# A change to a kernel

A Trainium2 kernel in raw Bass. Each change is traced through the code before it is run; then its result is given, and at the end why.

## The inputs

From the reference program:

~~~python
D_MODEL = 1024
BATCH = 1
SEQ = 256
DEPTH = 2
CTX_LEN = 256
GRID_W = 64
N_HEADS = 16
HEAD_DIM = D_MODEL // N_HEADS
D_FF = 2816
N_MIXERS = 2
NA_KH_MAX = 8
NA_KW = 16
NA_QC = 16
NA_KBW = 2 * NA_KW
CONV_W = 3
ROPE_BASE = 10000.0
N_MOD = 9
N_NA_LAYERS = (DEPTH + N_MIXERS - 1) // N_MIXERS
N_CONV_LAYERS = DEPTH // N_MIXERS
DN_ALPHA = (2.0 * DEPTH) ** 0.25
DN_BETA = (8.0 * DEPTH) ** -0.25
LN_EPS = 1e-6
N_META = 16
CHUNK = 128
PAD = CHUNK
ROPE_THETA = 10000.0
EPS = 1e-6
LB_FLOOR = 1e-30
RET_HEADS = 4
RET_DK = 128
RET_DV = 256
HG_HEADS = 8
HG_DK = 128
HG_DV = 128
DA_HEADS = 8
DA_DH = 64
DA_DV = 2 * DA_DH
N_BRANCH = 3
BRANCH_WIDTH = 1024
Q_BLOCK = 128
MASK_VALUE = -1e30
RET_QK_W = RET_HEADS * RET_DK
RET_V_W = RET_HEADS * RET_DV
HG_K_W = HG_HEADS * HG_DK
HG_V_W = HG_HEADS * HG_DV
DA_QK_W = DA_HEADS * 2 * DA_DH
DA_V_W = DA_HEADS * DA_DV
IN_WIDTH = sum(IN_SPLITS)
F32 = jnp.float32
_drawn_inputs = setup_inputs
def setup_inputs(seed=0):
    out = dict(first_inputs(seed))
    for name, value in second_inputs(seed + 1).items():
        if name != "x":
            out[name + "_2"] = value
    return out
def setup_inputs(seed=0):
    import zlib
    import numpy as np
    out = dict(_drawn_inputs(seed))
    spreads = {}
    factors = {'na_rpb': 26.951,
     'hg_lb_2': 13.119,
     'da_subln_g_2': 4.827,
     'norm_ffn_g_2': 2.842,
     'ffn_conv_b_2': 5.51,
     'norm_final_g_2': 8.114}
    for name, (base, spread) in spreads.items():
        noise = np.random.default_rng([zlib.crc32(name.encode()), seed]).standard_normal(out[name].shape)
        drawn = base * np.exp(spread * noise) if base else spread * noise
        out[name] = jnp.asarray(drawn.astype(out[name].dtype))
    for name, factor in factors.items():
        out[name] = (out[name] * factor).astype(out[name].dtype)
    return out
~~~

## The kernel

This version passes the check below. Parts that the changes do not touch are left out, as marked.

~~~python
from contextlib import ExitStack
import math
import numpy as np
import concourse.bass as bass
from concourse import mybir
F32 = mybir.dt.float32
F32R = mybir.dt.float32r
I32 = mybir.dt.int32
ALU = mybir.AluOpType
ACT = mybir.ActivationFunctionType
AX = mybir.AxisListType
P = 128
D = 1024
KT = D // P
F = 2816
FT = F // P
SEQ = 256
# ... lines 18 to 20 left out
T2 = N_META + SEQ
# ... lines 22 to 32 left out
GRID_W, GRID_H = 64, SEQ // 64
RH = 4
HH = 8
DH = 8
# ... lines 37 to 39 left out
TURN = 4
CHUNKS = ((0, 128), (128, 128), (256, 16))
# ... lines 42 to 94 left out
    for n, (t0, w) in enumerate(CHUNKS):
# ... lines 96 to 110 left out
def gemm_steps(w):
    steps = []
    def add(name, units, src, layer=0, t0=0, T=SEQ, kch=SHALLOW, unroll=False):
        steps.append(dict(name=name, units=units, src=src, layer=layer, t0=t0, T=T, kch=kch, unroll=unroll))
    def plain(ap, col0=0):
        v = ap.rearrange("(k p) n -> p k n", p=P)
        def src(u, k0, nk):
# ... lines 118 to 121 left out
    def paired(ap, first, second):
        v = ap.rearrange("(k p) n -> p k n", p=P)
        def src(u, k0, nk):
# ... lines 125 to 127 left out
    for layer in range(DEPTH):
        for r in range(3):
            T = T1 if (layer, r) == (0, 0) else SEQ
            if r != 1:
                half = 0 if r == 0 else 1
# ... lines 133 to 147 left out
    for layer in range(DEPTH):
# ... lines 149 to 173 left out
    U, S = 0, 0
# ... lines 175 to 186 left out
RPB_W = 128
def two_block_kernel(nc, w, tokens, meta, cols_d, const1_d, const2_d, rpb_d, rpb_skew, out_d):
    steps, n_chunks = gemm_steps(w)
    ctx = ExitStack()
    with ctx:
        def sem(name):
            return ctx.enter_context(nc.semaphore(name))
        base = 16512
        arena = nc.sbuf_usable_end - 64
        class Region:
            def __init__(self, at):
                self.at = at
            def take(self, name, shape, dt=F32):
                off = (self.at + 31) // 32 * 32
                size = 4 * int(np.prod(shape[1:]))
                self.at = off + size
                assert self.at <= arena, (name, self.at, arena)
                return nc.alloc_sbuf_tensor_at(name, shape, dt, offset=off)
        R = Region(base)
# ... lines 206 to 213 left out
        ones = R.take("ones", [P, P])
# ... lines 215 to 217 left out
        RS = R.take("RS", [P, 2, T1])
        epsc = R.take("epsc", [P, 2])
        dst = R.take("dst", [P, 4, 4])
        common_end = R.at
        A = Region(common_end)
# ... lines 223 to 250 left out
        NQ = A4.take("NQ", [P, KT, SEQ])
        NK = A4.take("NK", [P, KT, T1])
# ... lines 253 to 264 left out
        A5.at = max(A5.at, e1_end)
        con2 = Region(arena // 32 * 32 - 4 * NC2 - 32).take("con2", [P, NC2])
        B = Region(common_end)
        H = B.take("H", [P, KT, T2])
        NHh = B.take("NHh", [P, KT, T2], F32R)
        nhl_at = B.at
        NHl = B.take("NHl", [P, KT, T2], F32R)
        SQ = Region(nhl_at).take("SQ", [P, KT, T2])
        b_inner = B.at
        Y = B.take("Y", [P, KT, T2])
        oh_at = B.at
        OH = B.take("OH", [P, KT, T2], F32R)
# ... lines 277 to 285 stand in the diff
        assert B.at <= arena - 4 * NC2 - 96
        QB = Region(oh_at).take("QB", [P, KT, T2])
        QB1 = Region(x_at).take("QB1", [P, KT, T2])
        DEC = Region(x_at).take("DEC", [P, 3 * RH, T2])
# ... lines 290 to 296 stand in the diff
        G2L = B2.take("G2L", [P, FT, T2], F32R)
        CB = B2.take("CB", [P, 4, T2])
        SG2 = B2.take("SG2", [P, 4, T2])
        assert B2.at <= arena - 4 * NC2 - 96
        TN = Region(b_inner).take("TN", [P, KT, T2])
        PS = ctx.enter_context(nc.psum_tensor("PS", [P, 8, PW], F32))
# ... lines 303 to 314 left out
        s_free = sem("units_evacuated")
# ... lines 316 to 330 left out
        s_var = sem("square_sums")
# ... lines 332 to 401 left out
        def bc(ap, n):
            return bass.AP(ap.tensor, ap.offset, [ap.ap[0], [0, n], *ap.ap[1:]])
        def sm(name, c=0):
            names = ("ag", "ag_", "gate", "gate_", "xg", "xb", "ab", "ab_", "lbm0", "lbm1", "olb0", "olb1",
                     "sub", "lam", "t0", "t1", "t2", "t3")
            at = names.index(name + "_" * c) * KT
            return small[:, at:at + KT]
# ... lines 409 to 413 left out
        def bank(p, j, n=1):
# ... lines 415 to 421 left out
        def ones_sum(dst, src, n):
            for k in range(n):
                last = nc.tensor.matmul(dst, ones[:], src[:, k, :], start=(k == 0), stop=(k == n - 1))
            return last
# ... lines 426 to 458 left out
        s_rope2 = sem("roped")
# ... lines 460 to 462 left out
        s_rd = sem("ret_scores_decayed")
# ... lines 464 to 480 left out
        s_hf = sem("hg_forget_pairs")
        s_hr = sem("hg_right_exponents")
# ... lines 483 to 489 stand in the diff
        s_ot = sem("head_gated")
        s_oth = sem("head_high")
        s_tail_low = sem("head_low")
# ... lines 493 to 502 left out
        s_rxl = sem("rms_low_halves")
        s_meta = sem("meta_loaded")
# ... lines 505 to 562 stand in the diff
            if n:
                pe.wait_ge(s_vc, 3 * (3 * s["layer"] + s["values"]) + n)
            else:
                pe.wait_ge(s_free, s["U0"] + 2)
            for f in range(KT):
                last = nc.tensor.transpose(PS[0:wd, 4 + f // 4, (f % 4) * P:(f % 4 + 1) * P],
                                           src[:, f, t0:t0 + wd], ident)
            last.then_inc(s_vt, 1)
        def values_act(act, s, n):
            t0, wd = CHUNKS[n]
            act.wait_ge(s_vt, 3 * (3 * s["layer"] + s["values"]) + n + 1)
            nc.scalar.copy(VT[0:wd, n, :].rearrange("p (a t) -> p a t", a=2), PS[0:wd, 4:6, :]).then_inc(s_vc, 1)
        def rope_first(s):
            return 24 * s["layer"] + (8 if s["at"] == 7168 else 0)
        def rope_pe(pe, s, tiles, freed):
            first = rope_first(s)
            rot = cc("rot_d" if s["at"] == 7168 else "rot_r", P)
            pe.wait_ge(s_free, freed)
            for u in tiles:
                if first + u >= 2:
                    pe.wait_ge(s_rope1, first + u - 1)
                nc.tensor.matmul(PS[:, 6 + u % 2, 0:T2], rot, MI[:, u, :], start=True, stop=True).then_inc(s_rot, 1)
        def rope_dve(dve, s, tiles):
            first = rope_first(s)
            sin = cc("sin_d" if s["at"] == 7168 else "sin_r")
            for u in tiles:
# ... lines 589 to 600 stand in the diff
            for u in range(n):
                pool.wait_ge(s_rot, first + u + 1)
                nc.gpsimd.tensor_tensor(MI[:, u, :], MI[:, u, :], cos, ALU.mult).then_inc(s_ropec, 1)
        def ret_pe(pe, layer, U_end, early):
            pe.wait_ge(s_free, U_end + 2)
            u0, hh0 = 3 * RH * layer, tail_first(layer, 0)
            pe.wait_ge(s_rope2, 24 * layer + 8)
            pe.wait_ge(s_vc, 3 * (3 * layer + 1))
            for u in range(3 * RH):
                h, n = divmod(u, 3)
                t0, wd = CHUNKS[n]
                if u >= 4:
# ... lines 613 to 666 stand in the diff
                    dve.wait_ge(s_rs, u0 + 3 * h + n + 1)
                    nc.vector.scalar_tensor_tensor(ret_scores(h, n)[0:wd, t0:T2],
# ... lines 669 to 686 stand in the diff
            nc.tensor.matmul(PS[:, 6, 0:2], ones[:], sm("t0")[:, 0:2], start=True, stop=True).then_inc(s_lams, 1)
        def lambda_act(act, layer):
            act.wait_ge(s_lams, layer + 1)
            nc.scalar.activation(sm("t1")[:, 0:2], PS[:, 6, 0:2], ACT.Exp).then_inc(s_lame, 1)
        def lambda_products(layer):
            lp = COLS["lam"] + 4 * layer
            nc.vector.tensor_tensor(sm("t0")[:, 0:2], cols[:, lp:lp + 4:2], cols[:, lp + 1:lp + 4:2],
# ... lines 694 to 699 left out
            link(nc.vector.tensor_scalar(sm("sub")[:, 0:1], col("subln", layer), 1.0 - lambda_init, None, ALU.mult))
        def da_pe(pe, s, U_end, early):
            layer = s["layer"]
            pe.wait_ge(s_free, U_end + 2)
            u0, hh0 = DU * layer, tail_first(layer, 2)
            rope_pe(pe, s, (14, 15), U_end + 2)
            pe.wait_ge(s_vc, 3 * (3 * layer + 3))
            for t in range(DU + 7):
                if t < DU:
                    h, n = divmod(t, 3)
                    t0, wd = CHUNKS[n]
                    if t >= 2:
                        pe.wait_ge(s_dm, u0 + t - 1)
                    if n == 0:
                        pe.wait_ge(s_rope2, 24 * layer + 17 + h)
                    for m in range(2):
                        r = slice(64 * m, 64 * m + 64)
                        last = nc.tensor.matmul(PS[0:wd, 2 * (t % 2) + m, 0:t0 + wd], MI[r, h, t0:t0 + wd],
                                                MI[r, 8 + h, 0:t0 + wd], start=True, stop=True)
                    last.then_inc(s_ds, 1)
                if 6 <= t < DU + 6:
                    u = t - 6
                    h, n = divmod(u, 3)
# ... lines 723 to 732 stand in the diff
                        last.then_inc(s_o, 1)
                    if n != 2:
                        last.then_inc(s_dp, 1)
                if 4 <= t < DU + 4:
# ... lines 737 to 739 left out
                    pe.wait_ge(s_dw, u0 + u + 1)
                    if u:
                        pe.wait_ge(s_dc, u0 + u)
                    for c in range(n + 1):
                        k0, kw = CHUNKS[c]
                        last = nc.tensor.transpose(PS[0:kw, 4, c * P:c * P + wd], MG[0:wd, u % 2, k0:k0 + kw],
                                                   con1[0:wd, 0:wd])
# ... lines 747 to 759 stand in the diff
                    t0, wd = CHUNKS[n]
                    act.wait_ge(s_dt, u0 + u + 1)
                    if u >= 2:
                        hu, nu = divmod(u - 2, 3)
                        if nu == 2:
                            act.wait_ge(s_o, hh0 + hu + 1)
                        else:
                            act.wait_ge(s_dp, 2 * (DH * layer + hu) + nu + 1)
# ... lines 768 to 774 left out
                if 2 <= t < DU + 2:
                    u = t - 2
                    h, n = divmod(u, 3)
                    t0, wd = CHUNKS[n]
                    act.wait_ge(s_dx, u0 + u + 1)
                    for m in range(2):
                        e = MJ[0:wd, 2 * (u % 4) + m, 0:t0 + wd]
# ... lines 782 to 807 stand in the diff
                    t0, wd = CHUNKS[n]
                    dve.wait_ge(s_de, u0 + u + 1)
                    st = dst[0:wd, u % 4, :]
                    link(nc.vector.reciprocal(st[:, 2:4], st[:, 2:4]))
                    if u >= 2:
                        dve.wait_ge(s_dt, u0 + u - 1)
# ... lines 814 to 818 left out
                if 1 <= t <= DU:
# ... lines 820 to 822 left out
                    dve.wait_ge(s_ds, u0 + u + 1)
                    b = 2 * (u % 2)
                    c = 2 * (u % 4)
                    s = MJ[0:wd, c:c + 2, 0:t0 + wd]
                    if u >= 4:
                        dve.wait_ge(s_dw, u0 + u - 3)
                    mask = bc(con2[0:wd, C2["dmask"] + n * T2:C2["dmask"] + n * T2 + t0 + wd], 2)
                    nc.vector.scalar_tensor_tensor(s, PS[0:wd, b:b + 2, 0:t0 + wd], 64 ** -0.5, mask,
# ... lines 831 to 840 stand in the diff
                    early_split(1)
            early_gate(0)
# ... lines 843 to 848 stand in the diff
        ST = flat(CBT)[:, 0:2 * D].rearrange("p (n f) -> p n f", n=2)
        LEVEL_PE = 1 + 2 * NL
# ... lines 851 to 893 left out
        def hg_pe(pe, layer, U_end, early):
            pe.wait_ge(s_free, U_end + 2)
# ... lines 896 to 900 left out
            hg_scores(K_, Q_).then_inc(s_ht, 1)
# ... lines 902 to 915 left out
            for n in range(2):
                pe.wait_ge(s_ha, a + HA_KT + n + 1)
                for h in range(HH):
                    f = slice(h * P, (h + 1) * P)
                    last = nc.tensor.matmul(PS[:, 4 * (1 - n) + h // 4, (h % 4) * P:(h % 4 + 1) * P],
                                            KDT[:, n, f], VT[:, n, f], start=True, stop=True)
# ... lines 922 to 951 stand in the diff
        HA_LEVEL = 1
        HA_KT = HA_LEVEL + NL + 2
        HAC = HA_KT + 2
        HPO = 2 + NL
        def hg_logs(act, layer):
            act.wait_ge(s_hf, 4 * (layer + 1))
            nc.scalar.activation(EX[:], EX[:], ACT.Ln)
            nc.scalar.activation(CBT, CBT, ACT.Ln).then_inc(s_ha, 1)
        def level_exps(act, layer, n):
# ... lines 961 to 964 left out
            nc.scalar.activation(e, e, ACT.Exp).then_inc(s_ha, 1)
        def hg_act(act, layer, early_split, early_gate):
# ... lines 967 to 972 left out
            nc.scalar.activation(sm("t0"), CBT[:, :, 2 * P - 1], ACT.Exp).then_inc(s_ha, 1)
            act.wait_ge(s_hd, d + HD_END + 1)
            nc.scalar.activation(EX[:, :, 0:2 * P], EX[:, :, 0:2 * P], ACT.Exp).then_inc(s_ha, 1)
            for n in range(2):
                act.wait_ge(s_ht, t + LEVEL_PE + n + 1)
                nc.scalar.copy(KDT[:, n, :].rearrange("p (a t) -> p a t", a=2),
                               PS[:, 2 * n:2 * n + 2, :]).then_inc(s_ha, 1)
            early_gate(1)
# ... lines 981 to 1010 stand in the diff
            left_exponents(pool, layer, 0)
        def left_exponents(pool, layer, n):
# ... lines 1013 to 1020 left out
            nc.gpsimd.tensor_tensor(left, ref, cl, ALU.subtract).then_inc(s_hp, 1)
        def hg_pool(pool, layer):
# ... lines 1023 to 1027 left out
            nc.gpsimd.tensor_tensor(Q_, Q_, MJ[:], ALU.mult).then_inc(s_hp, 1)
# ... lines 1029 to 1080 left out
        def hg_dve(dve, link, layer, early_split, early_gate):
# ... lines 1082 to 1096 left out
            def pick_level(n, c):
# ... lines 1098 to 1104 left out
                for t0, wd, src in parts:
                    src = src.rearrange("p a (h t) -> p (a h) t", t=wd)
# ... lines 1107 to 1110 left out
            def end_exponents():
# ... lines 1112 to 1115 left out
                nc.vector.tensor_tensor(e2, ref, c2, ALU.subtract).then_inc(s_hd, 1)
# ... lines 1117 to 1132 left out
            nc.vector.tensor_tensor(k2, k2, EX[:, :, 0:2 * P], ALU.mult).then_inc(s_hd, 1)
# ... lines 1134 to 1136 left out
            nc.vector.tensor_copy(ST[:, 0, :].rearrange("p (a t) -> p a t", a=2), PS[:, 4:6, :]).then_inc(s_hd, 1)
            dve.wait_ge(s_hd, d + HD_END + 3)
            dve.wait_ge(s_ht, t + LEVEL_PE + 4)
            for h in range(HH):
                f = slice(h * P, (h + 1) * P)
                last = nc.vector.scalar_tensor_tensor(ST[:, 1, f], ST[:, 0, f], sm("t0")[:, h:h + 1],
                                                      PS[:, h // 4, (h % 4) * P:(h % 4 + 1) * P],
                                                      ALU.mult, ALU.add)
            last.then_inc(s_hd, 1)
            early_gate(1)
# ... lines 1147 to 1168 stand in the diff
            pe.wait_ge(s_mod, ADA // TURN)
            for n in range(4):
                if n >= 2:
# ... lines 1172 to 1176 left out
            for u in range(2 * KT):
                if u >= 2:
                    pe.wait_ge(s_nr1, u - 1)
                src = NQ if u < KT else NK
# ... lines 1181 to 1243 left out
        def na_dve(dve, link):
            a0, a1 = col("hg_lb", 0, KT), col("hg_lb", KT, KT)
            link(nc.vector.tensor_tensor(sm("t0"), a0, a1, ALU.max))
# ... lines 1247 to 1252 left out
            sin = con1[:, C1["sin"]:C1["sin"] + SEQ]
# ... lines 1254 to 1309 left out
        def rms_act(act, m):
            act.wait_ge(s_rsum, m + 1)
            nc.scalar.activation(RS[:, 0, 0:T2], PS[:, VAR_BANK, 0:T2], ACT.Ln, bias=epsc[:, 0:1],
                                 scale=1.0 / D).then_inc(s_rln, 1)
# ... lines 1314 to 1380 left out
        def _(pe):
# ... lines 1382 to 1384 left out
            def ada_part(n, c):
                t, x = divmod(n, TURN)
                if n < ADA_FIRST:
                    src = raw0[:, 4 * n + c]
                    if c == 0:
                        pe.wait_ge(s_raw0[n], 128)
                else:
                    A = 4 * (n - ADA_FIRST) + c
                    src = parts_at[part_slot[A]]
# ... lines 1394 to 1419 left out
            def early_chunk(s, x):
# ... lines 1421 to 1423 left out
                if c == 0:
                    pe.wait_ge(s_free, s["U0"] + u + (2 if s["n"] == 1 else 1))
# ... lines 1426 to 1431 left out
                        last = nc.tensor.matmul(PS[:, b + j, 0:T2], wl, xh, start=False, stop=(c == 1 and k == 3))
                last.then_inc(s_chunk, 1)
            for n_step, s in enumerate(steps):
# ... lines 1435 to 1442 stand in the diff
                    mh, ml = (XH, XL) if (s["layer"] == 0 and s["r"] == 1) else (GH, GL)
                elif name in ("store", "gate", "forget", "mgate", "conv"):
                    mh, ml = NHh, NHl
                elif name == "branch":
                    mh, ml = OH, OL
                elif name == "add":
                    mh, ml = (NHh, NHl) if len(s["kch"]) == 2 else (G2H, G2L)
                def rows_ready(u, c, k_end):
                    if not rolled(s) and u:
# ... lines 1452 to 1457 stand in the diff
                        pe.wait_ge(s_hl, s["hid0"] + 2 - FT + k_end)
                    if name == "add" and len(s["kch"]) == 2:
# ... lines 1460 to 1462 left out
                def gemm_unit(u, p, S, slot0):
                    kch = s["kch"]
                    for c, (k0, nk) in enumerate(kch):
                        pe.wait_ge(s_low, S + c + 5)
                        rows_ready(u, c, k0 + nk)
                        if c == 0:
                            pe.wait_ge(s_free, s["U0"] + u + 1)
# ... lines 1470 to 1483 left out
                def sum_pair(v):
                    pe.wait_ge(s_acc, 5 * (norms + 1))
                    nc.tensor.matmul(PS[:, SUM_BANK, 0:T], ones[:], row_acc(T), start=True, stop=False)
                    pe.wait_ge(s_free, s["U0"] + v + 3)
                    return ones_pair(SUM_BANK, X, T, v)
                U_end, nch = s["U0"] + s["units"], len(s["kch"])
# ... lines 1490 to 1508 left out
                if s.get("norm"):
                    sum_pair(3).then_inc(s_sum, 1)
                    if norms == 0:
                        pe.wait_ge(s_mod, sum(U is None or U + 1 < U_end for U in turn_unit))
# ... lines 1513 to 1524 left out
                if name == "v":
                    na_pe(pe, U_end)
# ... lines 1527 to 1533 stand in the diff
            def split_high(S, slot, nk):
                act.wait_ge(s_raw[slot], 8 * (S - slot) + 32)
                act.wait_ge(s_chunk, S + 1)
                nc.scalar.copy(high[:, slot, 0:nk, :], raw[:, slot, 0:nk, :]).then_inc(s_high, 1)
            def split_x_high(m):
                for k in range(0, KT, 2):
                    act.wait_ge(s_modd, KT * m + k + 2)
                    T = T1 if m < 2 else SEQ
                    nc.scalar.copy(XH[:, k:k + 2, 0:T], TQ[:, k:k + 2, 0:T]).then_inc(s_xh, 1)
            def residual_rows(m, T):
                for k in range(KT):
                    dst = X[:, k, 0:T] if m < 5 else H[:, k, N_META:T2]
                    nc.scalar.activation(dst, TC[:, k, 0:T], ACT.Identity, bias=sm("xb")[:, k:k + 1],
                                         scale=sm("xg")[:, k:k + 1]).then_inc(s_res, 1)
# ... lines 1548 to 1562 left out
            for n_step, s in enumerate(steps):
                name, T = s["name"], s["T"]
                def epilogue(u, p):
# ... lines 1566 to 1572 left out
                    elif name == "cgate":
                        act.wait_ge(s_chunk, done)
                        act.wait_ge(s_free, U + 1)
                        nc.scalar.copy(SG[:, p:p + 1, 0:T], bank(p, 0)[:, :, 0:T]).then_inc(s_act, 1)
# ... lines 1577 to 1581 left out
                    elif name == "forget":
                        act.wait_ge(s_chunk, done)
                        ps = bank(p, 0, 2)[:, :, 0:T]
                        nc.scalar.activation(MI[:, bass.ds(8 + 2 * u, 2), :], ps, ACT.Sigmoid).then_inc(s_act, 1)
                        nc.scalar.activation(MI[:, bass.ds(16 + 2 * u, 2), :], ps, ACT.Sigmoid,
                                             scale=-1.0).then_inc(s_act, 1)
                    elif name == "conv":
# ... lines 1589 to 1591 left out
                        for j in range(2):
                            ft = FT * j + u
                            nc.scalar.activation(CB[:, 2 * p + j:2 * p + j + 1, :], bank(p, j)[:, :, 0:T], ACT.Identity,
                                                 bias=col("conv_b", s["layer"] * 2 * FT + ft),
                                                 scale=col("conv_w", (3 * s["layer"] + 2) * 2 * FT + ft)
# ... lines 1597 to 1622 left out
                if name == "gate" and s["tile"] == 16:
# ... lines 1624 to 1636 left out
                if name == "gate" and s["tile"] == 32:
                    level_exps(act, s["layer"], 0)
                if s.get("norm"):
# ... lines 1640 to 1645 left out
                    nc.scalar.activation(RS[:, 0, 0:T], PS[:, VAR_BANK, 0:T], ACT.Ln, bias=epsc[:, 0:1],
                                         scale=1.0 / D).then_inc(s_ln, 1)
# ... lines 1648 to 1680 left out
        def _(dve):
            chain = [0]
            def link(ins):
                chain[0] += 1
                ins.then_inc(s_chain, 1)
                dve.wait_ge(s_chain, chain[0])
# ... lines 1687 to 1699 left out
            def columns(m):
                layer, r = divmod(m, 3)
                ng = (layer * 3 + r - 1) if m else None
                for c in range(2 if m < 2 else 1):
                    shift, scale, _ = vectors(m, c)
# ... lines 1705 to 1713 left out
                    link(nc.vector.tensor_scalar(sm("gate", c), vectors(m, c)[2], 0.5 if m % 3 != 1 else 1.0, None,
                                                 ALU.mult))
# ... lines 1716 to 1748 left out
            def ada_modulation(t):
# ... lines 1750 to 1752 left out
                bias = col("ada_b", 4 * TURN * t, 4 * TURN).rearrange("p (x j) -> p x j", j=4)
# ... lines 1754 to 1895 left out
                if name == "gate" and s["tile"] == 32:
# ... lines 1897 to 1912 left out
                if name == "gate" and s["tile"] == 32:
# ... lines 1914 to 1958 left out
        def _(pool):
# ... lines 1960 to 2002 left out
            for s in steps:
                U_end = s["U0"] + s["units"]
# ... lines 2005 to 2018 left out
                if s["name"] == "res" and s["layer"] == 0 and s["r"] == 0:
# ... lines 2020 to 2022 left out
                    for j in range(6):
                        pool.wait_ge(s_free, U_end + 3 + j)
                        for rp in range(2):
                            src = bass.AP(rpb_skew.tensor, (1 - rp + j) * RPB_W + GRID_W - 1,
# ... lines 2027 to 2074 left out
~~~

## The check

Each version is built for the chip and then run in the instruction-level simulator with its race detector on. The run must end, and the outputs must be finite and agree with the reference within bounds. A version can fail by a data race, a semaphore race, a deadlock, NaN or inf, wrong values, a read of memory that it has not written, or a refusal by the build. The simulator fills memory that was never written with NaN and refuses most reads of bytes that still belong to an earlier tile.

## Change 1, to the kernel above

~~~diff
--- before.py
+++ after.py
@@ -277,9 +277,7 @@
         ol_at = B.at
         OL = B.take("OL", [P, KT, T2], F32R)
         VT = B.take("VT", [P, 3, D])
-        sx_at = B.at
-        SX = B.take("SX", [P, 2, 2, T2])
-        SY = B.take("SY", [P, 2, 2, T2])
+        EX = B.take("EX", [P, KT, T2])
         MI = B.take("MI", [P, 24, T2])
         MJ = B.take("MJ", [P, 8, T2])
         MG = B.take("MG", [P, 8, T2])
@@ -290,7 +288,6 @@
         GR1 = Region(x_at + 4 * KT * T2).take("GR1", [P, 6, T2])
         GR2 = Region(con1_at + 4 * P).take("GR2", [P, 2, T2])
         GR = Region(x_at).take("GR", [P, KT, T2])
-        EX = Region(sx_at).take("EX", [P, KT, T2])
         AM = Region(ol_at).take("AM", [P, KT, T2])
         B2 = Region(b_inner)
         G2H = B2.take("G2H", [P, FT, T2], F32R)
@@ -483,7 +480,9 @@
         s_hq = sem("hg_operands")
         s_hk = sem("hg_scores_picked")
         s_o = sem("head_out")
+        s_oev = sem("head_gated_out")
         s_osq = sem("head_squared")
+        s_osum = sem("head_sum_copied")
         s_oms = sem("head_square_sum")
         s_oln = sem("head_log")
         s_ord = sem("head_rdev")
@@ -505,58 +504,56 @@
         ident = con1[:, 0:P]
         def tail_first(layer, n):
             return layer * 16 + (0, 4, 8)[n]
-        def tail_count(layer, n):
-            return layer * 16 + (4, 8, 16)[n]
+        def evac_first(layer, n):
+            return 8 * layer + (0, 4)[n]
+        def pair_first(layer, n):
+            return 12 * layer + 4 * n
+        def half_first(layer, n):
+            return 6 * layer + 2 * n
         def cc(name, w=T2, at=0):
             return con2[:, C2[name] + at:C2[name] + at + w]
-        def out_bank(n, h):
-            return (2, 4, 0)[h % 3] if n == 0 else 5 + h % 2
-        def tail_act_square(act, n, hh, h):
-            ne = 2 if n == 0 else 1
-            act.wait_ge(s_o, hh + 1)
-            if hh >= 2:
-                act.wait_ge(s_oms, hh - 1)
-            b = out_bank(n, h)
-            nc.scalar.activation(SX[:, hh % 2, 0:ne, :], PS[:, b:b + ne, 0:T2], ACT.Square).then_inc(s_osq, 1)
-        def tail_pe(pe, n, hh, h):
-            ne = 2 if n == 0 else 1
-            pe.wait_ge(s_osq, hh + 1)
-            if hh >= 1:
-                pe.wait_ge(s_oln, hh)
-            ones_sum(PS[:, 7, 0:T2], SX[:, hh % 2], ne).then_inc(s_oms, 1)
-        def tail_act_rdev(act, n, hh, h):
-            act.wait_ge(s_oms, hh + 1)
-            if hh >= 2:
-                act.wait_ge(s_ot, hh - 1)
-            rs = RS[:, hh % 2, 0:T2]
-            nc.scalar.activation(rs, PS[:, 7, 0:T2], ACT.Ln, bias=epsc[:, 0:1],
+        def ret_out_bank(h):
+            return (2, 4, 0, 6)[h]
+        def hg_out_bank(v):
+            return 2 * v
+        def head_rdev(n, half):
+            if n == 0:
+                return MJ[:, 2 * half:2 * half + 2, :]
+            return (MJ[:, 0:8, :] if n == 1 else MI[:, 16:24, :])[:, 4 * half:4 * half + 4, :]
+        def pair_rdev(n, v):
+            if n == 0:
+                return bc(MJ[:, v, :], 2)
+            return (MJ[:, 0:8, :] if n == 1 else MI[:, 16:24, :])[:, 2 * v:2 * v + 2, :]
+        def tail_logs(act, layer, n, half):
+            if n == 2:
+                act.wait_ge(s_osum, DH * layer + 4 * half + 4)
+                src = head_rdev(2, half)
+            else:
+                act.wait_ge(s_oms, tail_first(layer, n) + 2 * half + 2)
+                b, w_ = ((2, 0)[half], 2) if n == 0 else (4 * half, 4)
+                src = PS[:, b:b + w_, 0:T2]
+            nc.scalar.activation(head_rdev(n, half), src, ACT.Ln, bias=epsc[:, 0:1],
                                  scale=1.0 / (256 if n == 0 else 128)).then_inc(s_oln, 1)
-            act.wait_ge(s_oln, hh + 1)
+        def tail_exps(act, layer, n, half):
+            act.wait_ge(s_oln, half_first(layer, n) + half + 1)
+            rs = head_rdev(n, half)
             nc.scalar.activation(rs, rs, ACT.Exp, scale=-0.5).then_inc(s_ord, 1)
-        def tail_act_high(act, n, hh, h):
-            ne = 2 if n == 0 else 1
-            act.wait_ge(s_ot, hh + 1)
-            nc.scalar.copy(OH[:, h * ne:(h + 1) * ne, :], SY[:, hh % 2, 0:ne, :]).then_inc(s_oth, 1)
-        def tail_dve_gate(dve, link, n, hh, h):
-            ne = 2 if n == 0 else 1
-            b = out_bank(n, h)
-            dve.wait_ge(s_ord, hh + 1)
-            if h >= 2:
-                dve.wait_ge(s_tail_low, hh - 1)
-            rs, sy = RS[:, hh % 2, 0:T2], SY[:, hh % 2, 0:ne, :]
+        def tail_high(act, layer, n, v):
+            act.wait_ge(s_ot, pair_first(layer, n) + v + 1)
+            nc.scalar.copy(OH[:, 2 * v:2 * v + 2, :], EX[:, 2 * v:2 * v + 2, :]).then_inc(s_oth, 1)
+        def tail_scale(dve, layer, n, v):
+            dve.wait_ge(s_ord, half_first(layer, n) + v // 2 + 1)
+            y = EX[:, 2 * v:2 * v + 2, :]
             if n == 2:
-                nc.vector.scalar_tensor_tensor(sy[:, 0, :], PS[:, b, 0:T2], sm("sub")[:, 0:1], rs,
+                nc.vector.scalar_tensor_tensor(y, y, sm("sub")[:, 0:1], pair_rdev(2, v),
                                                ALU.mult, ALU.mult).then_inc(s_ot, 1)
             else:
-                link(nc.vector.tensor_tensor(sy, PS[:, b:b + ne, 0:T2], bc(rs, ne), ALU.mult))
-                gate = MI[:, 16 + 2 * h:18 + 2 * h, :] if n == 0 else MG[:, h:h + 1, :]
-                nc.vector.tensor_tensor(sy, sy, gate, ALU.mult).then_inc(s_ot, 1)
-        def tail_dve_low(dve, n, hh, h):
-            ne = 2 if n == 0 else 1
-            sy = SY[:, hh % 2, 0:ne, :]
-            dve.wait_ge(s_oth, hh + 1)
-            t = slice(h * ne, (h + 1) * ne)
-            nc.vector.tensor_tensor(OL[:, t, :], sy, OH[:, t, :].bitcast(F32), ALU.subtract).then_inc(s_tail_low, 1)
+                nc.vector.tensor_tensor(y, y, pair_rdev(n, v), ALU.mult).then_inc(s_ot, 1)
+        def tail_low(dve, layer, n, v):
+            dve.wait_ge(s_oth, pair_first(layer, n) + v + 1)
+            t = slice(2 * v, 2 * v + 2)
+            nc.vector.tensor_tensor(OL[:, t, :], EX[:, t, :], OH[:, t, :].bitcast(F32),
+                                    ALU.subtract).then_inc(s_tail_low, 1)
         def values_pe(pe, s, n):
             t0, wd = CHUNKS[n]
             src = (MI[:, 8:16, :], MJ, MI[:, 16:24, :])[s["values"]]
@@ -589,12 +586,12 @@
                 dve.wait_ge(s_rot, first + u + 1)
                 if u >= 2:
                     dve.wait_ge(s_rope2, first + u - 1)
-                nc.vector.tensor_tensor(SX[:, u % 2, 0, :], PS[:, 6 + u % 2, 0:T2], sin,
+                nc.vector.tensor_tensor(EX[:, u % 2, :], PS[:, 6 + u % 2, 0:T2], sin,
                                         ALU.mult).then_inc(s_rope1, 1)
             for u in tiles:
                 dve.wait_ge(s_rope1, first + u + 1)
                 dve.wait_ge(s_ropec, first + u + 1)
-                nc.vector.tensor_tensor(MI[:, u, :], MI[:, u, :], SX[:, u % 2, 0, :], ALU.add).then_inc(s_rope2, 1)
+                nc.vector.tensor_tensor(MI[:, u, :], MI[:, u, :], EX[:, u % 2, :], ALU.add).then_inc(s_rope2, 1)
         def rope_pool(pool, s, n):
             first = rope_first(s)
             cos = cc("cos_d" if s["at"] == 7168 else "cos_r")
@@ -613,54 +610,61 @@
                     pe.wait_ge(s_rd, u0 + u - 3)
                 nc.tensor.matmul(PS[0:wd, ret_bank(u), 0:T2 - t0], MI[:, 4 + h, t0:t0 + wd], MI[:, h, t0:T2],
                                  start=True, stop=True).then_inc(s_rs, 1)
+            ev0 = evac_first(layer, 0)
+            def square_sum(h):
+                pe.wait_ge(s_osq, hh0 + h + 1)
+                pe.wait_ge(s_oev, ev0 + (1 if h < 2 else h + 1))
+                ones_sum(PS[:, (2, 3, 0, 1)[h], 0:T2], MI[:, 8 + 2 * h:10 + 2 * h, :], 2).then_inc(s_oms, 1)
             for h in range(RH):
                 pe.wait_ge(s_rd, u0 + 3 * (h if h < 2 else RH - 1) + 3)
-                if h >= 3:
-                    pe.wait_ge(s_ot, hh0 + h - 2)
                 for e in range(2):
                     for n, (t0, wd) in enumerate(CHUNKS):
-                        last = nc.tensor.matmul(PS[:, out_bank(0, h) + e, t0:T2],
+                        last = nc.tensor.matmul(PS[:, ret_out_bank(h) + e, t0:T2],
                                                 VT[0:wd, n, h * 256 + e * P:h * 256 + (e + 1) * P],
                                                 ret_scores(h, n)[0:wd, t0:T2], start=(n == 0), stop=(n == 2))
                 last.then_inc(s_o, 1)
                 if h:
-                    if h == 1:
-                        pe.wait_ge(s_rd, u0 + 3 * RH)
-                    tail_pe(pe, 0, hh0 + h - 1, h - 1)
-            pe.wait_ge(s_ot, hh0 + 2)
+                    square_sum(h - 1)
             early(0)
-            tail_pe(pe, 0, hh0 + RH - 1, RH - 1)
+            square_sum(RH - 1)
             early(1)
-            pe.wait_ge(s_oln, hh0 + RH)
+            pe.wait_ge(s_oev, ev0 + RH)
+            pe.wait_ge(s_osq, hh0 + RH)
             early(2)
             early(3)
+            pe.wait_ge(s_oln, half_first(layer, 0) + 2)
         def ret_bank(u):
             return (0, 1, 6, 7)[u % 4]
         def ret_scores(h, n):
             return (MJ if h < 2 else MG)[:, 3 * (h % 2) + n, :]
         def ret_act(act, layer, early_split, early_gate):
             hh0 = tail_first(layer, 0)
-            for h in range(RH + 2):
-                if h < RH:
-                    tail_act_square(act, 0, hh0 + h, h)
-                if h >= 2:
-                    tail_act_high(act, 0, hh0 + h - 2, h - 2)
-                if 1 <= h <= RH:
-                    tail_act_rdev(act, 0, hh0 + h - 1, h - 1)
-                if h == RH:
-                    early_split(0)
-            for u in range(2):
-                early_gate(u)
-                early_split(2 * u + 1)
-                if u == 0:
-                    early_split(2)
+            for h in range(RH):
+                act.wait_ge(s_o, hh0 + h + 1)
+                b = ret_out_bank(h)
+                nc.scalar.activation(MI[:, 8 + 2 * h:10 + 2 * h, :], PS[:, b:b + 2, 0:T2],
+                                     ACT.Square).then_inc(s_osq, 1)
+            tail_logs(act, layer, 0, 0)
+            early_split(0)
+            tail_logs(act, layer, 0, 1)
+            tail_exps(act, layer, 0, 0)
+            tail_exps(act, layer, 0, 1)
+            early_split(1)
+            early_gate(0)
+            tail_high(act, layer, 0, 0)
+            early_split(2)
+            tail_high(act, layer, 0, 1)
+            tail_high(act, layer, 0, 2)
+            early_gate(1)
+            tail_high(act, layer, 0, 3)
+            early_split(3)
         def ret_decays(act, layer):
             for h in range(RH):
                 nc.scalar.activation(DEC[:, 3 * h:3 * h + 3, :],
                                      cc("gap", 3 * T2).rearrange("p (n t) -> p n t", n=3), ACT.Exp,
                                      scale=math.log1p(-2.0 ** (-5.0 - h))).then_inc(s_dec, 1)
         def ret_dve(dve, link, layer, early_split, early_gate):
-            u0, hh0 = 3 * RH * layer, tail_first(layer, 0)
+            u0 = 3 * RH * layer
             dve.wait_ge(s_dec, RH * (layer + 1))
             for h in range(RH):
                 for n, (t0, wd) in enumerate(CHUNKS):
@@ -669,18 +673,26 @@
                                                    PS[0:wd, ret_bank(3 * h + n), 0:T2 - t0], P ** -0.5,
                                                    DEC[0:wd, 3 * h + n, t0:T2],
                                                    ALU.mult, ALU.mult).then_inc(s_rd, 1)
-            for h in range(RH + 1):
-                if h < RH:
-                    tail_dve_gate(dve, link, 0, hh0 + h, h)
-                else:
-                    early_split(0)
-                if h:
-                    tail_dve_low(dve, 0, hh0 + h - 1, h - 1)
-            for u in range(2):
-                early_gate(u)
-                early_split(2 * u + 1)
-                if u == 0:
-                    early_split(2)
+            hh0 = tail_first(layer, 0)
+            for h in range(RH):
+                dve.wait_ge(s_o, hh0 + h + 1)
+                b = ret_out_bank(h)
+                nc.vector.tensor_tensor(EX[:, 2 * h:2 * h + 2, :], PS[:, b:b + 2, 0:T2],
+                                        MI[:, 16 + 2 * h:18 + 2 * h, :], ALU.mult).then_inc(s_oev, 1)
+            early_split(0)
+            tail_scale(dve, layer, 0, 0)
+            tail_scale(dve, layer, 0, 1)
+            early_split(1)
+            early_gate(0)
+            tail_scale(dve, layer, 0, 2)
+            tail_low(dve, layer, 0, 0)
+            early_split(2)
+            tail_scale(dve, layer, 0, 3)
+            tail_low(dve, layer, 0, 1)
+            tail_low(dve, layer, 0, 2)
+            early_gate(1)
+            tail_low(dve, layer, 0, 3)
+            early_split(3)
         DU = 3 * DH
         def lambda_pe(pe, layer):
             pe.wait_ge(s_lamp, layer + 1)
@@ -723,10 +735,10 @@
                     t0, wd = CHUNKS[n]
                     pe.wait_ge(s_dc, u0 + u + 1)
                     if n == 0 and h >= 2:
-                        pe.wait_ge(s_ot, hh0 + h - 1)
+                        pe.wait_ge(s_osq, hh0 + h - 1)
                     for c in range(n + 1):
                         k0, kw = CHUNKS[c]
-                        last = nc.tensor.matmul(PS[:, out_bank(2, h), t0:t0 + wd], VT[0:kw, c, h * P:(h + 1) * P],
+                        last = nc.tensor.matmul(PS[:, 5 + h % 2, t0:t0 + wd], VT[0:kw, c, h * P:(h + 1) * P],
                                                 flat(MG[0:kw, 2 + 2 * (u % 2):4 + 2 * (u % 2), :])[:, c * P:c * P + wd],
                                                 start=(c == 0), stop=(c == n))
                     if n == 2:
@@ -747,13 +759,16 @@
                     last.then_inc(s_dt, 1)
                 if t >= 7 and (t - 7) % 3 == 2:
                     h = (t - 7) // 3
-                    tail_pe(pe, 2, hh0 + h, h)
+                    pe.wait_ge(s_osq, hh0 + h + 1)
+                    if h:
+                        pe.wait_ge(s_osum, DH * layer + h)
+                    ones_sum(PS[:, 7, 0:T2], MI[:, 16 + h:17 + h, :], 1).then_inc(s_oms, 1)
                 if t in (25, 26, 28, 29):
                     pe.wait_ge(s_dm, u0 + DU)
                     early((25, 26, 28, 29).index(t))
         def da_act(act, layer, early_split, early_gate):
             u0, hh0 = DU * layer, tail_first(layer, 2)
-            for t in range(DU + 9):
+            for t in range(DU + 8):
                 if 5 <= t < DU + 5:
                     u = t - 5
                     h, n = divmod(u, 3)
@@ -782,26 +797,36 @@
                         last = nc.scalar.activation(e, e, ACT.Exp, bias=dst[0:wd, u % 4, m:m + 1],
                                                     accum_out=dst[0:wd, u % 4, 2 + m:3 + m])
                     last.then_inc(s_de, 1)
-                if t >= 7 and (t - 7) % 3 == 2 and t < DU + 7:
-                    tail_act_square(act, 2, hh0 + (t - 7) // 3, (t - 7) // 3)
-                if t >= 8 and (t - 8) % 3 == 2:
-                    tail_act_rdev(act, 2, hh0 + (t - 8) // 3, (t - 8) // 3)
-                if t >= 9 and (t - 9) % 3 == 2:
-                    tail_act_high(act, 2, hh0 + (t - 9) // 3, (t - 9) // 3)
+                if t >= 7 and (t - 7) % 3 == 2:
+                    h = (t - 7) // 3
+                    act.wait_ge(s_o, hh0 + h + 1)
+                    nc.scalar.copy(EX[:, h, :], PS[:, 5 + h % 2, 0:T2])
+                    nc.scalar.activation(MI[:, 16 + h, :], PS[:, 5 + h % 2, 0:T2], ACT.Square).then_inc(s_osq, 1)
                 if t == 28:
                     early_split(0)
                 if t == 29:
                     early_split(1)
-                if t == 31:
+                if t == 30:
                     early_gate(0)
                     early_split(2)
-            early_gate(1)
+                if t == 31:
+                    early_gate(1)
+                if t >= 8 and (t - 8) % 3 == 2:
+                    h = (t - 8) // 3
+                    act.wait_ge(s_oms, hh0 + h + 1)
+                    nc.scalar.copy(MI[:, 16 + h, :], PS[:, 7, 0:T2]).then_inc(s_osum, 1)
             early_split(3)
+            for half in range(2):
+                tail_logs(act, layer, 2, half)
+            for half in range(2):
+                tail_exps(act, layer, 2, half)
+            for v in range(4):
+                tail_high(act, layer, 2, v)
         def da_dve(dve, link, s, early_split, early_gate):
             layer = s["layer"]
-            u0, hh0 = DU * layer, tail_first(layer, 2)
+            u0 = DU * layer
             rope_dve(dve, s, (14, 15))
-            for t in range(DU + 11):
+            for t in range(DU + 6):
                 if 3 <= t < DU + 3:
                     u = t - 3
                     h, n = divmod(u, 3)
@@ -831,10 +856,6 @@
                                                    ALU.mult, ALU.add).then_inc(s_dm, 1)
                     dve.wait_ge(s_dm, u0 + u + 1)
                     nc.vector.tensor_reduce(dst[0:wd, u % 4, 0:2], s, AX.X, ALU.max, negate=True).then_inc(s_dx, 1)
-                if t >= 10 and (t - 10) % 3 == 2:
-                    tail_dve_low(dve, 2, hh0 + (t - 10) // 3, (t - 10) // 3)
-                if t >= 9 and (t - 9) % 3 == 2:
-                    tail_dve_gate(dve, link, 2, hh0 + (t - 9) // 3, (t - 9) // 3)
                 if t == 28:
                     early_split(0)
                 if t == 29:
@@ -843,6 +864,12 @@
             early_split(2)
             early_gate(1)
             early_split(3)
+            tail_scale(dve, layer, 2, 0)
+            tail_scale(dve, layer, 2, 1)
+            for v in range(4):
+                tail_low(dve, layer, 2, v)
+                if v < 2:
+                    tail_scale(dve, layer, 2, v + 2)
         NL = len(LEVELS)
         Q_, CBT, K_ = MI[:, 0:8, :], MI[:, 8:16, :], MI[:, 16:24, :]
         KDT = flat(QB[:])[:, 0:2 * D].rearrange("p (n f) -> p n f", n=2)
@@ -922,30 +949,35 @@
                 last.then_inc(s_ht, 1)
             pe.wait_ge(s_hd, d + HDV)
             pe.wait_ge(s_hp, p + HPO)
-            u0 = tail_first(layer, 1)
-            for u in range(HH // 2 + 2):
-                if u < HH // 2:
-                    if u >= 2:
-                        pe.wait_ge(s_ot, u0 + u - 1)
-                    for h in (2 * u, 2 * u + 1):
-                        f = slice(h * P, (h + 1) * P)
-                        for n, (t0, wd) in enumerate(CHUNKS):
-                            out = PS[:, 2 * (u % 2) + h % 2, t0:t0 + wd]
-                            last = nc.tensor.matmul(out, VT[0:wd, n, f], AM[0:wd, h, t0:t0 + wd], start=True,
-                                                    stop=(n == 0))
-                            if n:
-                                last = nc.tensor.matmul(out, ST[:, n - 1, f], Q_[:, h, t0:t0 + wd], start=False,
-                                                        stop=True)
-                    last.then_inc(s_o, 1)
-                if 1 <= u <= HH // 2:
-                    v = u - 1
-                    pe.wait_ge(s_osq, u0 + v + 1)
-                    if v:
-                        pe.wait_ge(s_oln, u0 + v)
-                    for x in range(2):
-                        last = nc.tensor.matmul(PS[:, 4 + x, 0:T2], ones[:], SX[:, v % 2, x, :],
-                                                start=True, stop=True)
-                    last.then_inc(s_oms, 1)
+            u0, ev0 = tail_first(layer, 1), evac_first(layer, 1)
+            def outs(v):
+                if v == 3:
+                    pe.wait_ge(s_free, U_end + 4)
+                for h in (2 * v, 2 * v + 1):
+                    f = slice(h * P, (h + 1) * P)
+                    for n, (t0, wd) in enumerate(CHUNKS):
+                        out = PS[:, hg_out_bank(v) + h % 2, t0:t0 + wd]
+                        last = nc.tensor.matmul(out, VT[0:wd, n, f], AM[0:wd, h, t0:t0 + wd], start=True,
+                                                stop=(n == 0))
+                        if n:
+                            last = nc.tensor.matmul(out, ST[:, n - 1, f], Q_[:, h, t0:t0 + wd], start=False,
+                                                    stop=True)
+                last.then_inc(s_o, 1)
+            def square_sums(v):
+                pe.wait_ge(s_osq, u0 + v + 1)
+                pe.wait_ge(s_oev, ev0 + v + 1)
+                for x in range(2):
+                    last = nc.tensor.matmul(PS[:, hg_out_bank(v) + x, 0:T2], ones[:], QB[:, 2 * v + x, :],
+                                            start=True, stop=True)
+                last.then_inc(s_oms, 1)
+            outs(0)
+            outs(1)
+            outs(2)
+            square_sums(0)
+            outs(3)
+            for v in range(1, 4):
+                square_sums(v)
+            pe.wait_ge(s_oln, half_first(layer, 1) + 1)
         HD_CB = 1
         HD_END = HD_CB
         HDV = HD_END + 4
@@ -981,30 +1013,18 @@
             early_split(0)
             early_split(1)
             u0 = tail_first(layer, 1)
-            for u in range(HH // 2 + 2):
-                if u < HH // 2:
-                    act.wait_ge(s_o, u0 + u + 1)
-                    if u >= 2:
-                        act.wait_ge(s_oms, u0 + u - 1)
-                    b = 2 * (u % 2)
-                    nc.scalar.activation(SX[:, u % 2, :, :], PS[:, b:b + 2, 0:T2], ACT.Square).then_inc(s_osq, 1)
-                if u >= 2:
-                    v = u - 2
-                    act.wait_ge(s_ot, u0 + v + 1)
-                    nc.scalar.copy(OH[:, 2 * v:2 * v + 2, :], SY[:, v % 2, :, :]).then_inc(s_oth, 1)
-                if 1 <= u <= HH // 2:
-                    v = u - 1
-                    act.wait_ge(s_oms, u0 + v + 1)
-                    if v >= 2:
-                        act.wait_ge(s_ot, u0 + v - 1)
-                    rs = MJ[:, 2 * (v % 2):2 * (v % 2) + 2, :]
-                    nc.scalar.activation(rs, PS[:, 4:6, 0:T2], ACT.Ln, bias=epsc[:, 0:1],
-                                         scale=1.0 / P).then_inc(s_oln, 1)
-                    act.wait_ge(s_oln, u0 + v + 1)
-                    nc.scalar.activation(rs, rs, ACT.Exp, scale=-0.5).then_inc(s_ord, 1)
-                if u == HH // 2:
-                    early_split(2)
-                    early_split(3)
+            for v in range(4):
+                act.wait_ge(s_o, u0 + v + 1)
+                b = hg_out_bank(v)
+                nc.scalar.activation(QB[:, 2 * v:2 * v + 2, :], PS[:, b:b + 2, 0:T2], ACT.Square).then_inc(s_osq, 1)
+            tail_logs(act, layer, 1, 0)
+            early_split(2)
+            tail_logs(act, layer, 1, 1)
+            tail_exps(act, layer, 1, 0)
+            tail_exps(act, layer, 1, 1)
+            early_split(3)
+            for v in range(4):
+                tail_high(act, layer, 1, v)
         def hg_pool_first(pool, layer, U_end):
             pool.wait_ge(s_free, U_end + 2)
             nc.gpsimd.memset(AM[:], 0.0).then_inc(s_hp, 1)
@@ -1147,22 +1167,21 @@
             early_split(0)
             early_split(1)
             u0 = tail_first(layer, 1)
-            for u in range(HH // 2 + 1):
-                if u < HH // 2:
-                    dve.wait_ge(s_ord, u0 + u + 1)
-                    if u >= 2:
-                        dve.wait_ge(s_tail_low, u0 + u - 1)
-                    b, x, sy = 2 * (u % 2), 2 * (u % 2), SY[:, u % 2, :, :]
-                    link(nc.vector.tensor_tensor(sy, PS[:, b:b + 2, 0:T2], MJ[:, x:x + 2, :], ALU.mult))
-                    nc.vector.tensor_tensor(sy, sy, MG[:, 2 * u:2 * u + 2, :], ALU.mult).then_inc(s_ot, 1)
-                if u:
-                    v = u - 1
-                    dve.wait_ge(s_oth, u0 + v + 1)
-                    nc.vector.tensor_tensor(OL[:, 2 * v:2 * v + 2, :], SY[:, v % 2, :, :],
-                                            OH[:, 2 * v:2 * v + 2, :].bitcast(F32),
-                                            ALU.subtract).then_inc(s_tail_low, 1)
+            for v in range(4):
+                dve.wait_ge(s_o, u0 + v + 1)
+                b = hg_out_bank(v)
+                nc.vector.tensor_tensor(EX[:, 2 * v:2 * v + 2, :], PS[:, b:b + 2, 0:T2],
+                                        MG[:, 2 * v:2 * v + 2, :], ALU.mult).then_inc(s_oev, 1)
             early_split(2)
+            tail_scale(dve, layer, 1, 0)
+            tail_scale(dve, layer, 1, 1)
+            tail_low(dve, layer, 1, 0)
             early_split(3)
+            tail_scale(dve, layer, 1, 2)
+            tail_low(dve, layer, 1, 1)
+            tail_scale(dve, layer, 1, 3)
+            tail_low(dve, layer, 1, 2)
+            tail_low(dve, layer, 1, 3)
         NU = 4 * KT
         def na_pe(pe, U_end):
             pe.wait_ge(s_free, U_end + 2)
@@ -1435,8 +1454,6 @@
                 name, T, t0 = s["name"], s["T"], s["t0"]
                 if name == "res" and s["layer"] == 0 and s["r"] == 1:
                     pe.wait_ge(s_no_low, KT)
-                if name == "branch":
-                    pe.wait_ge(s_tail_low, tail_count(s["layer"], s["n"]))
                 if name in ("glu", "q", "k", "v", "cgate"):
                     mh, ml = XH, XL
                 elif name == "res":
@@ -1452,6 +1469,8 @@
                         return
                     if name in ("glu", "q", "cgate"):
                         pe.wait_ge(s_xl, 2 * norms + c + 1)
+                    if name == "branch":
+                        pe.wait_ge(s_tail_low, pair_first(s["layer"], s["n"]) + 2 * c + 2)
                     if s.get("after_rms"):
                         pe.wait_ge(s_rxl, 2 * rmss + c - 1)
                     if len(s["kch"]) > 2:
@@ -1527,7 +1546,6 @@
                 if "mixer" in s:
                     (ret_pe, hg_pe, da_pe)[s["mixer"]](pe, s if s["mixer"] == 2 else s["layer"], U_end,
                                                        lambda x: early_chunk(steps[n_step + 1], x))
-                    pe.wait_ge(s_ot, tail_count(s["layer"], s["mixer"]))
         @block.scalar
         def _(act):
             norms = rmss = 0
~~~

### Trace

1. Hunks in order.
 - Allocation: `SX` and `SY` go, and `EX` ([P, 8, T2]) takes their place.
 - New semaphores `s_oev` and `s_osum`; new counters `evac_first`, `pair_first`, `half_first`.
 - New helpers: `tail_logs`, `tail_exps`, `tail_scale`, `tail_high`, `tail_low`.
 - Rope: scratch moves from `SX[:, u % 2, 0]` to `EX[:, u % 2]`.
 - Retention: output banks (2,4,0,6), squares in `MI[8:16]`, sums in banks 2,3,0,1, rdevs in `MJ[0:4]`.
 - Differential attention: ScalarE evacuates to `EX`, squares in `MI[16:24]`, sums through bank 7.
 - Hg: outputs in banks 0..7, squares in `QB`, rdevs in `MJ`.
 - Branch: its wait moves into `rows_ready`; the final `s_ot` wait goes.

2. Space. `SX` and `SY` held 4 + 4 tiles of T2, and the old `EX` lay over exactly these at `sx_at`. The new `EX` has the same address range, so every later address stays, and `B.at` does not grow.

3. Counters. Retention gives 4 `s_o`, `s_osq`, `s_oms`; hg gives 4; differential gives 8, so 16 per layer, as `tail_first` (0,4,8) has it. `s_oev` gets 4 + 4 = 8 per layer. `s_ot`, `s_oth` and `s_tail_low` get 4 per mixer, 12 per layer. `s_oln` and `s_ord` get 2 per mixer, 6 per layer. `s_osum` gets 8 per layer, matching `DH * layer`. All bases agree for layer 1 too.

4. Retention banks. Scores use 0,1,6,7. Heads 0 and 1 write 2,3 and 4,5. Heads 2 and 3 wait `s_rd` at u0+12, when all twelve scores have left PSUM, so banks 0,1 and 6,7 are free. `square_sum(0)` writes bank 2 after `s_osq` 1 and `s_oev` 1; `square_sum(1)` writes bank 3, also head 0's, after the same evacuation. `square_sum(2)` waits `s_oev` 3 and `s_osq` 3 and writes bank 0; `square_sum(3)` waits 4 and writes bank 1. No sum lands on an unread output.

5. Retention buffers. Do squares overwrite the values in `MI[8:16]`? `ret_pe` waits `s_vc` for all three value copies before its outputs, and the square waits on `s_o`: closed. `MJ[0:4]` holds scores of heads 0 and 1; the logs wait `s_oms` at +2 or +4, and PE matmuls finish in order, so those reads are past. `bc(MJ[:, v, :], 2)` gives [P,2,T2], matching head v's two tiles.

6. Early chunks in retention. Their banks stand in left-out lines. Before `early(0)`, `square_sum(2)` has waited `s_oev` 3 and `s_osq` 3, so 4,5 are free. Before `early(2)`, the waits for 4 free 6,7. This fits the old order, where 4,5 were freed before `early(0)` and 7 before `early(2)`. The mixer ends on `s_oln` +2, releasing banks 0..3 for ordinary units.

7. Is there a cycle in retention? ScalarE: squares, logs 0, split 0, logs 1. PE delivers sum 3 after `early(0)`, which asks nothing of logs. VectorE finishes all four evacuations before any rdev wait. Then each high waits on its own scale and each low on its own high: low 2 needs high 2, which needs scale 2, issued before. It ends.

8. Differential loop. PE outputs of head h end at t=3h+8; ScalarE copies and squares at 3h+9; PE sums at 3h+9 and ScalarE copies bank 7 at 3h+10. Head 0: 8, 9, 9, 10. Head 3: 17, 18, 18, 19. Head 7: 29, 30, 30, 31. ScalarE runs to t=31 and PE to t=30, so the last head is included. Bank 5+h%2 is reused after `s_osq` of head h-2; the preceding `EX` copy is earlier on the strict-FIFO ScalarE. Bank 7 is reused after `s_osum`. `MI[16+h]` held values, whose transposes are behind the `s_vc` wait, and the sum overwrites the square only after `s_oms`.

9. Does rope of tiles 14,15 collide with the ScalarE write of `EX[:, 0]` or `[:, 1]`? Head 0's `s_o` needs `s_dc`, then `s_dt`, then `s_dw`, and the `s_dw` instruction follows both rope adds on VectorE's queue. Ordered.

10. Differential early gates move to t=30 and 31. `early(1)` was issued by PE at t=26 and `early(3)` at t=29, before the h=7 sum at t=30. VectorE's loop ends at t=29 and leads to its gates without waiting for the tail. No cycle shows.

11. Hg banks. v=2 uses 4,5, whose ST data was read under `HDV`; v=3 waits `s_free` U_end+4, met by both gates, which both engines issue before their tails. Sums v replace outputs v after both evacuations. The final wait covers only log half 0, banks 0..3, while half 1 may still read 4..7. Does the next unit touch these? The exact banks are left out; the retention finish releases 0..3 for the same kind of unit, and differential early chunks run where only 0..3 is free. The later branch waits `s_tail_low`, hence half 1's logs.

12. Hg buffers. `QB` lies on `OH`. `tail_high(v)` follows `s_ot`, `s_ord`, and the sums for v's half, so squares have been read. KDT's readers precede `s_o` on PE. `OL` lies on `AM`; heads 2v, 2v+1 have been multiplied before low v. `MJ`'s pool use is behind the `HPO` wait.

13. Branch. Chunk c=0 reads tiles 0..3, pairs 0 and 1, and waits +2; c=1 waits +4. Each low implies its high.

14. Can ScalarE `Square` and the VectorE multiply read the same PSUM banks at once? Both wait only for the same `s_o` in retention and hg, and nothing orders them. The Trainium skill's PSUM page says such read pairs raise `PSUM_COLLISION` on silicon. This is a real chip hazard. Neither access writes, so as memory accesses they do not conflict in value; whether the check's detector counts two reads is not shown by the lines.

15. The arithmetic keeps its meaning: gate times y before the rdev instead of after, squares taken from ungated PSUM. Inputs are F32, at most one from PSUM each, and no GpSimd PSUM access appears.

16. Forecast: all data dependences, counts and cycles close. The riskiest new access is the shared read of step 14, followed by `QB`/`OH` aliasing, closed by the `s_oms` to `s_oln` to `s_ord` to `s_ot` chain. A pass is the likelier result, with the bank conflict as the main way to fail.

Verdict before the run: it passes the check (chance of passing: 70 in 100).

### Result

The version failed with a data race.

~~~text
PsumBankConflict: PSUM bank conflict (core 0): Activation READ(PS) and the earlier DVE READ(PS) both use PSUM bank 2, partitions 0-31, and nothing orders them: the earlier instruction is DVE instruction #1071 and engine Activation is only synchronized with DVE instructions through #1066.
Prior Instruction I-23917 : DVE TensorTensor wait:S[head_out]>=1 out=[dt.float32@EX_103_set:[[2176, 128], [1, 544]]] in=[dt.float32@PS_set+1024:[[4096, 128], [512, 2], [1, 272]], dt.float32@MI_104_set+4352:[[6528, 128], [1, 544]]] op=AluOpType.mult  update:S[head_gated_out]++1
Current Instruction I-20137 : ACT Activation wait:S[head_out]>=1 out=[dt.float32@MI_104_set+2176:[[6528, 128], [1, 544]]] in=[dt.float32@PS_set+1024:[[4096, 128], [512, 2], [1, 272]], 0, 1, 0] func=ActivationFunctionType.Square  update:S[head_squared]++1
~~~

## Trying a fix

Step 14 of the trace found it. Both engines wait only `S[head_out]>=1`; the Activation `Square` of I-20137 then reads bank 2 beside DVE's TensorTensor I-23917, instruction #1071, with ordering known only through #1066. The same pair stands in `hg_act` and `hg_dve`. The `Square` has to wait for `s_oev`.

~~~diff
--- before.py
+++ after.py
@@ -642,4 +642,5 @@
             for h in range(RH):
                 act.wait_ge(s_o, hh0 + h + 1)
+                act.wait_ge(s_oev, evac_first(layer, 0) + h + 1)
                 b = ret_out_bank(h)
                 nc.scalar.activation(MI[:, 8 + 2 * h:10 + 2 * h, :], PS[:, b:b + 2, 0:T2],
@@ -1016,4 +1017,5 @@
             for v in range(4):
                 act.wait_ge(s_o, u0 + v + 1)
+                act.wait_ge(s_oev, evac_first(layer, 1) + v + 1)
                 b = hg_out_bank(v)
                 nc.scalar.activation(QB[:, 2 * v:2 * v + 2, :], PS[:, b:b + 2, 0:T2], ACT.Square).then_inc(s_osq, 1)
~~~

Each `Square` now follows the VectorE multiply of its own head or pair, while the multiplies wait only for `s_o`, so the pairs are ordered and no cycle forms. Bases 8 * layer and 8 * layer + 4 match the four `s_oev` increments per mixer. No space changes. The main risk is a second fault hidden so far, above all the hg finish, which waits for the first half's logs only, and the bank map of later units is left out. Chance of passing: 69 in 100.

The patched version passed the check.

The run confirms that the two new `s_oev` waits satisfy the check; no run tested the `hg` wait alone, and the patched version was not run on a chip. The patch cures the fault and gives up the overlap of each `Square` with the multiply on the same banks, which had to go. PE's own `s_oev` waits in `square_sum` and `square_sums` now follow from `s_osq` and could be dropped.

## Why change 1 failed

The Trainium skill's PSUM page forbids two engines one bank and quadrant at once, reads against reads included. It measured such ScalarE and VectorE reads raising `PSUM_COLLISION`, mostly with wrong data, so a chip can be expected to show both where the reads overlap. Before the change VectorE waited `s_ord`, which lay behind `s_oln`, `s_oms` and `s_osq`, hence behind the square, in both mixers.

The trace in hindsight. Step 14 found the pair, in both mixers, and cited the right page, then went wrong in weighing it. It said "as memory accesses they do not conflict in value", but the same page measures colliding readers mostly receiving wrong data. It left open whether the detector counts two reads; the printed lines did not settle that, and the run shows that it does. The lack of order was already plain from the identical `s_o` waits, which the step named, and from the removal of `tail_dve_gate`, whose `dve.wait_ge(s_ord, hh + 1)` had kept VectorE behind the square.

Step 16 then ranked this lack of order below a presumed pass, although step 14 had called it a real chip hazard. Steps 4 and 11 checked only PE's overwrites of the banks, not the two readers against each other. The recounted counters, banks and loop trips in steps 3, 4 and 8 hold.

To carry over. When a change adds a PSUM read on VectorE or ScalarE, or moves one to an earlier wait, check it against the other engine's reads of the same bank and quadrant, not only against writes. Two engines that read one bank and quadrant after the same semaphore count, with nothing else to order them, are an unordered bank conflict.
